# A change to a kernel

A Trainium2 kernel in raw Bass. Each change is traced through the code before it is run; then its result is given, and at the end why.

## The inputs

From the reference program:

~~~python
D_MODEL = 1024
BATCH = 1
SEQ = 256
DEPTH = 2
GRID_W = 64
CTX_LEN = 256
RMS_EPS = 1e-6
N_MOD = 9
FFN_HIDDEN = 2816
GM_GROUPS = 4
GM_WIDTH = 512
GM_CHUNK = 128
DN_HEADS = 4
DN_HEAD_DIM = 128
DN_WIDTH = DN_HEADS * DN_HEAD_DIM
DN_CONV = 5
DN_CHUNK = 64
MLA_HEADS = 8
MLA_NOPE = 64
MLA_ROPE = 32
MLA_QK = MLA_NOPE + MLA_ROPE
MLA_V = 64
MLA_WIDTH = MLA_HEADS * MLA_V
MLA_Q_LORA = 384
MLA_KV_LORA = 256
Q_BLOCK = 128
ROPE_BASE = 10000.0
N_BRANCH = 3
IN_SPLITS = (2 * GM_WIDTH, 3 * DN_WIDTH, DN_WIDTH, 4 * DN_HEADS, MLA_Q_LORA, MLA_KV_LORA + MLA_ROPE, N_BRANCH * D_MODEL)
IN_WIDTH = sum(IN_SPLITS)
kernel_name = 'hybrid_gmlp_deltanet_mla_prefix_dit'
_drawn_inputs = setup_inputs
def setup_inputs(seed: int = 0) -> dict:
    key = jax.random.key(seed)
    keys = iter(jax.random.split(key, 48))
    f32 = jnp.float32
    L, D = DEPTH, D_MODEL
    def nrm(shape, scale):
        return jax.random.normal(next(keys), shape, f32) * scale
    def gain(shape):
        return 1.0 + 0.05 * jax.random.normal(next(keys), shape, f32)
    dt = jnp.exp(jax.random.uniform(next(keys), (L, 2, DN_HEADS), f32, math.log(1e-3), math.log(1e-1)))
    a_log = jnp.log(jax.random.uniform(next(keys), (L, 2, DN_HEADS), f32, 1.0, 16.0))
    return {
        'x': nrm((BATCH, SEQ, D), 1.0),
        'c': nrm((BATCH, D), 1.0),
        'ctx': nrm((BATCH, CTX_LEN, D), 1.0),
        'c_ctx': nrm((D,), 1.0),
        'ada_w': nrm((L, D, N_MOD * D), D ** -0.5),
        'ada_b': nrm((L, N_MOD * D), 0.02),
        'ffn1_norm': gain((L, D)),
        'ffn1_w_gu': nrm((L, D, 2 * FFN_HIDDEN), D ** -0.5),
        'ffn1_w_down': nrm((L, FFN_HIDDEN, D), FFN_HIDDEN ** -0.5),
        'mix_norm': gain((L, D)),
        'w_in': nrm((L, D, IN_WIDTH), D ** -0.5),
        'gm_ln': gain((L, GM_WIDTH)),
        'gm_ws': nrm((L, GM_GROUPS, GM_CHUNK, GM_CHUNK), GM_CHUNK ** -0.5),
        'gm_bs': 1.0 + nrm((L, GM_GROUPS, GM_CHUNK), 0.1),
        'dn_conv': nrm((L, DN_CONV, 3 * DN_WIDTH), DN_CONV ** -0.5),
        'dn_a_log': a_log,
        'dn_dt_bias': jnp.log(jnp.expm1(dt)),
        'dn_out_norm': gain((L, DN_HEAD_DIM)),
        'mla_q_norm': gain((L, MLA_Q_LORA)),
        'mla_w_uq': nrm((L, MLA_Q_LORA, MLA_HEADS * MLA_QK), MLA_Q_LORA ** -0.5),
        'mla_kv_norm': gain((L, MLA_KV_LORA)),
        'mla_w_ukv': nrm((L, MLA_KV_LORA, MLA_HEADS * (MLA_NOPE + MLA_V)), MLA_KV_LORA ** -0.5),
        'mla_qk_norm_q': gain((L, MLA_QK)),
        'mla_qk_norm_k': gain((L, MLA_QK)),
        'w_branch_gm': nrm((L, GM_WIDTH, D), GM_WIDTH ** -0.5),
        'w_branch_dn': nrm((L, DN_WIDTH, D), DN_WIDTH ** -0.5),
        'w_branch_mla': nrm((L, MLA_WIDTH, D), MLA_WIDTH ** -0.5),
        'w_out': nrm((L, D, D), D ** -0.5),
        'ffn2_norm': gain((L, D)),
        'ffn2_w_gu': nrm((L, D, 2 * FFN_HIDDEN), D ** -0.5),
        'ffn2_w_down': nrm((L, FFN_HIDDEN, D), FFN_HIDDEN ** -0.5),
    }
def setup_inputs(seed=0):
    import zlib
    import numpy as np
    out = dict(_drawn_inputs(seed))
    spreads = {}
    factors = {'gm_ln': 3.185,
     'dn_out_norm': 3.54,
     'mla_q_norm': 8.0,
     'mla_kv_norm': 7.604,
     'mla_qk_norm_q': 8.0,
     'mla_qk_norm_k': 8.0}
    for name, (base, spread) in spreads.items():
        noise = np.random.default_rng([zlib.crc32(name.encode()), seed]).standard_normal(out[name].shape)
        drawn = base * np.exp(spread * noise) if base else spread * noise
        out[name] = jnp.asarray(drawn.astype(out[name].dtype))
    for name, factor in factors.items():
        out[name] = (out[name] * factor).astype(out[name].dtype)
    return out
~~~

## The kernel

This version passes the check below. Parts that the changes do not touch are left out, as marked.

~~~python
from contextlib import ExitStack
import numpy as np
import concourse.bass as bass
from concourse import mybir
F32 = mybir.dt.float32
F32R = mybir.dt.float32r
ACT = mybir.ActivationFunctionType
ALU = mybir.AluOpType
AX = mybir.AxisListType
P = 128
D = 1024
DC = D // P
SEQ = 256
CTX = 256
T = SEQ + CTX
DEPTH = 2
FFN = 2816
FC = FFN // P
EPS = 1e-6
GMW = 512
GMC = GMW // P
HEADS = 4
MH = 8
NOPE = 64
ROPE = 32
QK = NOPE + ROPE
LQ = 384
LKV = 256
GRID_W = 64
LEVELS = 7
UNIT = 256
PANEL = 8 * UNIT
RING = 3
HALF = PANEL // 2
HALVES = 3
ADA_PANELS = 36
ADA_FIRST = 8
ADA_PAIR = 2
PAR = {}
# ... lines 40 to 45 left out
NPAR = _at
CST = {}
# ... lines 48 to 52 left out
NCST = _at
def constants():
    c = np.zeros((P, NCST), np.float32)
    def put(name, a, rows=slice(0, P)):
        at, n = CST[name]
        c[rows, at:at + n] = a.reshape(a.shape[0], n)
# ... lines 59 to 93 left out
    def rows(w, cols):
        w = w[:, cols]
        return w.reshape(w.shape[0] // P, P, w.shape[1]).transpose(1, 0, 2)
    def half(a):
        if pending:
            out.append(np.concatenate([pending.pop(), a.reshape(P, -1)], axis=1))
        else:
            pending.append(a.reshape(P, -1))
    def put(*parts):
        assert not pending
        panel = np.zeros((P, PANEL), np.float32)
        at = 0
        for part in parts:
            flat = part.reshape(P, -1)
            panel[:, at:at + flat.shape[1]] = flat
            at += flat.shape[1]
        out.append(panel)
    def chunk(w, c0):
        a = rows(w, slice(c0, c0 + P))
        full = np.zeros((P, 8, P), np.float32)
        full[:, :a.shape[1], :a.shape[2]] = a
        half(full)
    def std(w, c0):
        chunk(w, c0)
        chunk(w, c0 + P)
    def ada_half(l, n):
        p, part = divmod(n, 2)
        half(rows(inp["ada_w"][l][part * 512:(part + 1) * 512], slice(p * UNIT, (p + 1) * UNIT)))
    def ada(l, p):
        ada_half(l, 2 * p)
        ada_half(l, 2 * p + 1)
# ... lines 125 to 194 left out
    def feat(v):
        return v.reshape(-1, P).T
    for l in range(DEPTH):
        def put(name, a, rows=slice(0, P)):
            at, n = PAR[name]
            out[rows, l, at:at + n] = a.reshape(a.shape[0], n)
# ... lines 201 to 212 left out
def modulation_params(inp):
    both = [np.concatenate([inp["ada_b"][l], inp["ffn1_norm"][l], inp["mix_norm"][l], inp["ffn2_norm"][l]])
            for l in range(DEPTH)]
    return np.stack(both).reshape(DEPTH, 96, P).transpose(2, 0, 1)
def panel_kinds():
    out, start = ["split"] * ADA_FIRST, {}
    def ffn(l, f, carry):
        start[l, "gu", f] = len(out)
        out.extend(["split"] * (FC // 2 * (2 + ADA_PAIR * carry)))
        start[l, "down", f] = len(out)
        out.extend(["split"] * (12 + 6 * carry))
# ... lines 224 to 237 left out
KINDS, START = panel_kinds()
N_PANELS = len(KINDS)
def product_owners():
    number, owner = {}, []
    def add(key, who):
        number[key] = len(owner)
        owner.append(who)
# ... lines 245 to 292 left out
def backbone(nc, wts, par_d, cst_d, mod_d, x_d, c_d, out_d, dbg=None):
    number, owner, counts = product_owners()
    split_before = np.cumsum([0] + [k != "raw" for k in KINDS]).tolist()
    with ExitStack() as ctx:
        def sb(name, shape, dt=F32):
            return ctx.enter_context(nc.sbuf_tensor(name, shape, dt))
        def sem(name):
            return ctx.enter_context(nc.semaphore(name))
# ... lines 301 to 317 left out
        SLOT = T * 4
        ARENA = 48 * SLOT
        base = -(-nc.sbuf_base // 32) * 32
        sb("arena", [P, 48 * T])
        def at(name, slot, n, dt=F32):
            return nc.alloc_sbuf_tensor_at(name, [P, n, T], dt, offset=base + slot * SLOT)
# ... lines 324 to 330 left out
        def view(at, n, w=T):
            return work[:, at * T:at * T + n * w].rearrange("p (n w) -> p n w", w=w)
# ... lines 333 to 348 left out
        S = view(16, 2)
        E = view(18, 2)
        EG = view(20, 2)
        att = view(22, 2)
        mt = view(24, 2)
        ml = view(26, 2)
        X = view(28, 2)
        XT = view(30, 2)
        Y = view(32, 2)
        gB = view(34, 2)
        vnew, nwT, kd, kg = mt, X, Y, gB
        vT = view(32, 2)
        acc = view(30, 2)
        CONV = 16 * T
# ... lines 363 to 372 left out
        expa = small[:, 160:168]
        gamc = small[:, 168:176].rearrange("p (d c) -> p d c", c=4)
        egam = small[:, 176:184].rearrange("p (d c) -> p d c", c=4)
        kds = small[:, 184:192].rearrange("p (d c) -> p d c", c=4)
        mx = small[:, 192:196]
        nb = small[:, 196:200]
# ... lines 379 to 385 left out
        bank = [ctx.enter_context(nc.psum_tensor(f"bank{i}", [P, 512], F32)) for i in range(8)]
        def C(name, rows=slice(0, P)):
            at, n = CST[name]
            return cst[rows, at:at + n]
        def par_of(name, a=0, b=None, rows=slice(0, P)):
            at, n = PAR[name]
            return par[rows, at + a:at + (n if b is None else b)]
        ident, ones = C("ident"), C("ones")
        tail = slice(NOPE, QK)
        def heads(ap):
            return ap.rearrange("p (h c) -> p h c", h=HEADS)
        cond_in = sem("cond_in")
        inputs_in = sem("inputs_in")
# ... lines 399 to 443 left out
        att_pt = sem("att_pt")
        att_o = sem("att_o")
        att_y = sem("att_y")
        conv_done = sem("conv_done")
        conv_silu = sem("conv_silu")
        tok_t = sem("tok_t")
        tok_c = sem("tok_c")
        dt_ready = sem("dt_ready")
        dt_ln = sem("dt_ln")
        g_ready = sem("g_ready")
        dpe = [sem(f"delta_product{d}") for d in range(2)]
        dact = [sem(f"delta_act{d}") for d in range(2)]
        ddve = [sem(f"delta_dve{d}") for d in range(2)]
        dpool = [sem(f"delta_pool{d}") for d in range(2)]
        decays_spread = [sem(f"decays_spread{d}") for d in range(2)]
        m_ready = sem("m_ready")
        yb_ready = sem("yb_ready")
        eps_ready = sem("eps_ready")
        act_step = sem("act_step")
        dve_step = sem("dve_step")
        pool_step = sem("pool_step")
        out_done = sem("out_done")
        ATT = [0, 4 * MH]
        S_BANKS = (0, 1, 4, 5)
        class Steps:
            def __init__(self, eng, s):
                self.eng, self.s, self.n = eng, s, 0
            def __call__(self, ins):
                ins.then_inc(self.s, 1)
                self.n += 1
                return self.n
            def wait(self, n=None):
                self.eng.wait_ge(self.s, self.n if n is None else n)
        def unit_plan():
            plan, n, m = {}, 0, 0
            def add(key, k):
                nonlocal n, m
                plan[key] = (n, m, k)
                n += 1
                m += k
# ... lines 484 to 498 left out
        def width(l):
            return T if l + 1 < DEPTH else SEQ
        def halves(nt):
            return [(0, slice(0, SEQ)), (1, slice(SEQ, T))][:nt // SEQ]
        def count_after(q, who):
            return counts[who][q + 1]
        def wait_drained(eng, key):
            q = number[key] if isinstance(key, tuple) else key
            eng.wait_ge(drained[owner[q]], count_after(q, owner[q]))
        def wait_product(eng, key):
            eng.wait_ge(prod, number[key] + 1)
        def bank_of(key):
            return bank[number[key] % 4]
        ORDER = [[2, 3, 0, 1], [3, 2, 1, 0]]
        D_PE, D_ACT, D_DVE, D_POOL = 18, 11, 16, 6
        block = ctx.enter_context(nc.Block())
        def half_source(slot, part):
            at = slot * PANEL + part * HALF
            return ring[:, at:at + HALF]
        class Splits:
            def __init__(self, one):
                self.one, self.n, self.r, self.per = one, 0, 0, 0
            def next(self, count=1):
                for _ in range(count):
                    while self.n < N_PANELS and KINDS[self.n] == "raw":
                        self.n += 1
                    if self.n >= N_PANELS:
                        return
                    self.one(self.n, split_before[self.n], self.r, self.per)
                    self.n += 1
            def past(self, start, half):
                self.upto(START[start] + half // 2 + 2)
            def upto(self, n):
                while self.n < min(n, N_PANELS):
                    if KINDS[self.n] == "raw":
                        self.n += 1
                    else:
                        self.next()
# ... lines 537 to 559 left out
            sp.wait_ge(out_done, 16 * DC)
        @block.gpsimd
        def _(pool):
            pool.memset(eps, EPS).then_inc(eps_ready, 1)
            pool.wait_ge(inputs_in, 16 * (DC + 2))
            for l in range(DEPTH):
                pool.wait_ge(att_y, ATT[l] + width(l) // P * MH)
                for a in (0, 258):
                    last = pool.memset(convin[:, :, :, a:a + 2], 0.0)
                last.then_inc(pads, 1)
                for j in range(4):
                    it = l * 4 + j
                    for n in range(1, LEVELS):
                        for d in range(2):
                            if n == 1:
                                pool.wait_ge(ddve[d], it * D_DVE + 4)
                            elif n == 2:
                                pool.wait_ge(ddve[d], it * D_DVE + 5)
                            else:
                                pool.wait_ge(dpe[d], it * D_PE + 2 + 2 * (n - 2))
                            dst = (ml if n % 2 == 0 else E)[:, d, :]
                            mask = C("level")[:, n * P:(n + 1) * P].unsqueeze(1).to_broadcast([P, HEADS, P])
                            pool.tensor_tensor(heads(dst), heads(mt[:, d, :]), mask, ALU.mult).then_inc(dpool[d], 1)
        @block.scalar
        def _(act):
            step = Steps(act, act_step)
            def round_panel(n, sb, r, per):
                for part in range(2):
                    b = 2 * sb + part
                    if part == 0:
                        act.wait_ge(panel_in[n % RING], 16 * (n // RING + 1) + r * (16 * per // RING))
                    if b >= HALVES:
                        act.wait_ge(half_used, b - HALVES + 1 + r * (2 * per))
                    act.activation(w_hi[:, b % HALVES, :], half_source(n % RING, part), ACT.Copy).then_inc(hi_ready, 1)
            splits = Splits(round_panel)
            def ada_copy(l, p, r=0, per=0):
                g = ADA_PANELS * l + p
                act.wait_ge(ada_product, g + 1 + r * per)
                if g:
                    act.wait_ge(ada_done, g + r * per)
                act.activation(ada_rows[:, :], bank[6][0:4, 0:UNIT], ACT.Copy).then_inc(ada_copied, 1)
            def square(key, k, src, rows=slice(0, P), w=T, buf=sq):
                n, m, _ = units[key]
                m += k
                if m >= 4:
                    act.wait_ge(summed, m - 3)
                act.activation(buf[rows, m % 4, 0:w], src, ACT.Square).then_inc(squares, 1)
            def root(key, size, w=T, rows=slice(0, P)):
                n, m, k = units[key]
                act.wait_ge(summed, m + k)
                if n >= 2:
                    act.wait_ge(scaled, n - 1)
                act.activation(rt[rows, n % 2, 0:w], bank[4 + n % 2][rows, 0:w], ACT.Sqrt, bias=eps[rows, :],
                               scale=1.0 / size).then_inc(roots, 1)
# ... lines 614 to 630 left out
            def ffn(l, f, w, carry):
# ... lines 632 to 636 left out
                def pair(i, loop=None):
                    r = 0 if loop is None else loop
                    more = r * body
                    def rounded(c):
                        act.wait_ge(drained["v"], v0 + 2 * i + c + 1 + 2 * more)
                        dst = flat[:, bass.ds(more * (2 * T) + (2 * i + c) * T, w)] if loop is not None else h_hi[:, 2 * i + c, 0:w]
                        act.activation(dst, sg[:, c, 0:w], ACT.Copy).then_inc(hidden_rounded, 1)
                    def gate(c):
                        act.wait_ge(prod, q0 + 1 + 4 * i + c + 4 * more)
                        if i:
                            act.wait_ge(hidden_ready, h0 + 2 * i + c - 1 + 2 * more)
                        act.activation(sg[:, c, 0:w], bank[(q0 + c) % 4][:, 0:w], ACT.Silu).then_inc(drained["a"], 1)
# ... lines 649 to 700 left out
            for l in range(DEPTH):
# ... lines 702 to 768 left out
                for i in range(nt * MH + 2):
                    if i < nt * MH:
# ... lines 771 to 774 left out
                        if a >= 4:
                            act.wait_ge(att_t, a - 3)
                        act.activation(pr[:, s, keys], bank[S_BANKS[s]][:, keys], ACT.Exp,
                                       scale=QK ** -0.5, bias=nb[:, s:s + 1],
                                       accum_out=rs[:, s:s + 1]).then_inc(att_exp, 1)
# ... lines 780 to 788 left out
                act.wait_ge(par_in, 16 * (l + 1))
                act.activation(t1, t1, ACT.Exp, scale=-1.0)
                act.activation(beta, gab[:, :, 8:16], ACT.Exp, scale=-1.0)
                step(act.activation(expa, par_of("a_log"), ACT.Exp))
                step.wait()
                act.activation(t1, t1, ACT.Ln, bias=ones[:, 0:1]).then_inc(dt_ln, 1)
                def conv_in(c):
                    key = (l, "qkv", c)
                    if c % 2 == 0:
                        splits.upto(START[l, "qkv"] + c // 2 + 2)
                    wait_product(act, key)
                    if 12 * l + c >= 3:
                        act.wait_ge(conv_done, 12 * l + c - 2)
                    act.activation(convin[:, c % 3, :, 2:258],
                                   bank_of(key)[:, :].rearrange("p (s w) -> p s w", s=2),
                                   ACT.Copy).then_inc(drained["a"], 1)
                def conv_out(c):
                    act.wait_ge(conv_done, 12 * l + c + 1)
                    dst = qT[:, c, :] if c < 4 else kT[:, c - 4, :] if c < 8 else vT[:, c % 2, :]
                    if c >= 10:
                        act.wait_ge(tok_t, 8 * l + c - 9)
                    act.activation(dst, acc[:, c % 2, :], ACT.Silu).then_inc(conv_silu, 1)
                def tok_copy(i):
                    act.wait_ge(tok_t, 8 * l + i + 1)
                    dst = (vtok if i < 4 else ktok)[:, :, (i % 4) * P:(i % 4 + 1) * P]
                    act.activation(dst, bank[6][:, :].rearrange("p (t c) -> p t c", t=4),
                                   ACT.Copy).then_inc(tok_c, 1)
                conv_in(0)
# ... lines 817 to 828 left out
                    if i > 0:
                        root((l, "qk", i - 1), 1.0)
                    if 2 <= i <= 5:
                        tok_copy(2 + i)
                    if i >= 5:
                        c = i - 5
                        if c == 1:
                            splits.upto(START[l, "z"] + 2)
                        elif c == 3:
                            splits.upto(START[l, "z"] + 3)
                        wait_product(act, (l, "z", c))
                        act.activation(sq[:, c, 0:w], bank_of((l, "z", c))[:, 0:w], ACT.Silu).then_inc(drained["a"], 1)
                for j in range(4):
                    it = l * 4 + j
                    for d in range(2):
                        A = bank[3 * d]
                        act.wait_ge(ddve[d], it * D_DVE + 1)
                        act.activation(E[:, d, :], E[:, d, :], ACT.Exp).then_inc(dact[d], 1)
                        act.activation(EG[:, d, :], A[:, :], ACT.Exp).then_inc(dact[d], 1)
                        act.wait_ge(ddve[d], it * D_DVE + 2)
                        act.activation(egam[:, d, :], gamc[:, d, :], ACT.Exp)
                        act.activation(kds[:, d, :], kds[:, d, :], ACT.Exp).then_inc(dact[d], 1)
                    for n in range(LEVELS):
                        for d in range(2):
                            act.wait_ge(dpe[d], it * D_PE + (3 if n == 0 else 2 + 2 * n))
                            act.activation((X if n == 0 else Y)[:, d, :], bank[3 * d][:, :],
                                           ACT.Copy).then_inc(dact[d], 1)
                    for d in range(2):
                        act.wait_ge(dpe[d], it * D_PE + 16)
                        act.activation(nwT[:, d, :], bank[3 * d][:, :], ACT.Copy, scale=-1.0).then_inc(dact[d], 1)
                for d in range(2):
                    act.wait_ge(ddve[d], (l * 4 + 4) * D_DVE)
                for i in range(4):
                    square((l, "o", i), 0, yb[:, i, 0:w], w=w, buf=o_sq)
                for i in range(4):
# ... lines 864 to 890 left out
        def _(pe):
            class Weights:
                def __init__(self):
                    self.n, self.part, self.r, self.per = 0, 0, 0, 0
                    self.release, self.left, self.following = None, None, None
                    self.unreported, self.owed, self.count = 0, 0, 0
                def raw(self):
                    n = self.n
                    assert KINDS[n] == "raw"
                    pe.wait_ge(panel_in[n % RING], 16 * (n // RING + 1))
                    self.n += 1
                    self.left, self.release = self.release, None
                    self.following = n % RING
                    self.owed = 0
                    return ring[:, n % RING * PANEL:(n % RING + 1) * PANEL]
# ... lines 906 to 922 left out
                def both(self):
                    assert self.part == 0
                    first = self.half()
                    left, owed = self.left, self.owed
                    second = self.half()
                    self.left, self.owed, self.unreported = left, owed, 2
                    return first, second
                def used(self, ins):
                    self.count += 1
                    if self.left is not None:
                        ins.then_inc(panel_left[self.left], 1)
                        self.left = None
                    elif self.owed and self.count > 1:
                        ins.then_inc(half_used, 1)
                        self.owed -= 1
                    if self.following is not None:
                        self.release, self.following = self.following, None
                    return ins
            weights = Weights()
            def free_bank(key):
                q = number[key]
                if q >= 4:
                    wait_drained(pe, q - 4)
            def product(out, parts, signal):
                for n, (lhsT, rhs) in enumerate(parts):
                    last = weights.used(pe.matmul(out, lhsT, rhs, start=n == 0, stop=n == len(parts) - 1))
                if signal is not None:
                    last.then_inc(signal, 1)
            def split_matmul(out, lhs, rhs, start, stop):
                for n, (a, b) in enumerate(((0, 0), (1, 0), (0, 1))):
                    last = weights.used(pe.matmul(out, lhs[a], rhs[b], start=start and n == 0, stop=stop and n == 2))
                return last
            def ada_turn(l, p, r=0, per=0):
                pe.wait_ge(ada_copied, ADA_PANELS * l + p + 1 + r * per)
                for c in range(2):
                    at = 2 * (2 * p + c)
                    out = bank[7][:, at:at + 2] if isinstance(r, int) else bank[7][:, bass.ds(r * (4 * per) + at, 2)]
                    last = pe.matmul(out, ada_rows[:, c * P:(c + 1) * P], C("fold", slice(0, 4)), start=True,
                                     stop=True)
                last.then_inc(ada_done, 1)
# ... lines 963 to 976 left out
            def sums(key, w=T, buf=sq):
                n, m, count = units[key]
                if n >= 2:
                    pe.wait_ge(roots, n - 1)
                for k in range(count):
                    pe.wait_ge(squares, m + k + 1)
                    pe.matmul(bank[4 + n % 2][:, 0:w], ones, buf[:, (m + k) % 4, 0:w],
                              start=k == 0, stop=k == count - 1).then_inc(summed, 1)
            def std(keys, w, src, ready, base):
                for c, key in enumerate(keys):
                    w2 = weights.half()
                    free_bank(key)
                    for k in range(DC):
                        if ready is not None:
                            pe.wait_ge(ready, base + k + 1)
                        last = split_matmul(bank_of(key)[:, 0:w], [x[:, k, :] for x in w2],
                                            [x[:, k, 0:w] for x in src], k == 0, k == DC - 1)
                    ready = None
                    last.then_inc(prod, 1)
            def head_sum(key, hd, w=T):
                n, m, count = units[key]
                if hd == 0:
                    pe.wait_ge(roots, n - 1)
                pe.wait_ge(squares, m + hd + 1)
                pe.matmul(bank[4 + n % 2][0:32, 0:w], C("pick", slice(0, QK))[:, 31 - hd:63 - hd],
                          sq[0:QK, (m + hd) % 4, 0:w], start=hd == 0, stop=hd == count - 1).then_inc(summed, 1)
            def streamed(outs, w, src, ready, base):
                for c, w2 in enumerate(weights.both()):
                    outs[c] = (outs[c], w2)
                for k in range(DC):
                    pe.wait_ge(ready, base + k + 1)
                    for out, w2 in outs:
                        last = split_matmul(out, [x[:, k, :] for x in w2], [x[:, k, 0:w] for x in src], k == 0,
                                            k == DC - 1)
                        if k == DC - 1:
                            last.then_inc(prod, 1)
# ... lines 1013 to 1096 left out
            for l in range(DEPTH):
# ... lines 1098 to 1157 left out
                def rotate_q(hd):
                    wait_drained(pe, (l, "q_spread", hd))
                    if hd or l:
                        pe.wait_ge(q_ready, MH * l + hd)
                    pe.matmul(bank[6][tail, 0:SEQ], C("rot", tail), qq[tail, hd, 0:SEQ], start=True,
                              stop=True).then_inc(q_rot, 1)
                pe.wait_ge(krw_ready, l + 1)
                pe.wait_ge(scaled, units[(l, "cq")][0] + 1)
                def spread(kind, w):
                    n = units[(l, kind)][0]
                    pe.wait_ge(inverted, 2 * l + 1 + (kind == "q"))
                    for hd in range(MH):
                        key = (l, kind + "_spread", hd)
                        free_bank(key)
                        pe.matmul(bank_of(key)[:, 0:w], ident[0:MH, hd:hd + 1].to_broadcast([MH, P]),
                                  rt[0:MH, n % 2, 0:w], start=True, stop=True).then_inc(prod, 1)
                        if kind == "q" and hd:
                            rotate_q(hd - 1)
# ... lines 1176 to 1189 left out
                for i in range(na + 3):
# ... lines 1191 to 1198 left out
                    if 1 < i <= na + 1:
# ... lines 1200 to 1204 left out
                        for n in range(nk):
                            last = pe.transpose(bank[2 + a % 2][:, n * P:(n + 1) * P], pr[:, a % 4, n * P:(n + 1) * P],
                                                ident)
                        last.then_inc(att_t, 1)
                    if i > 2:
# ... lines 1210 to 1222 left out
                def turn(i, src):
                    if 8 * l + i:
                        pe.wait_ge(tok_c, 8 * l + i)
                    for t in range(4):
                        last = pe.transpose(bank[6][:, t * P:(t + 1) * P], src[:, t * P:(t + 1) * P], ident)
                    last.then_inc(tok_t, 1)
                for p in range(6):
# ... lines 1230 to 1244 left out
                for j in range(4):
                    it = l * 4 + j
                    tiles = [ORDER[d][j] for d in range(2)]
                    def each(what, d):
                        for hd in range(HEADS):
                            last = what(hd, slice(hd * P, (hd + 1) * P), slice(tiles[d] * P, (tiles[d] + 1) * P))
                        last.then_inc(dpe[d], 1)
                    def mm(out, lhsT, rhs, start=True, stop=True):
                        return pe.matmul(out, lhsT, rhs, start=start, stop=stop)
                    for d in range(2):
                        pe.wait_ge(decays_spread[d], it + 1)
                        if it:
                            pe.wait_ge(ddve[d], it * D_DVE - 1)
                        mm(bank[6][:, 4 * d:4 * d + 4], C("upto" if d == 0 else "from"),
                           g[:, tiles[d], 4 * d:4 * d + 4])
                    for d in range(2):
                        A, upto = bank[3 * d], C("upto" if d == 0 else "from")
                        each(lambda hd, c, t: mm(A[:, c], gB[:, d, c], upto), d)
                    for d in range(2):
                        B, K = bank[3 * d + 1], bank[3 * d + 2]
                        if it:
                            pe.wait_ge(ddve[d], it * D_DVE)
                        def pairs(hd, c, t):
                            mm(B[:, c], kT[:, hd, t], kT[:, hd, t])
                            return mm(K[:, c], kT[:, hd, t], qT[:, hd, t])
                        each(pairs, d)
                    for d in range(2):
                        pe.wait_ge(ddve[d], it * D_DVE + 5)
                        pe.wait_ge(dact[d], it * D_ACT + 2)
                        each(lambda hd, c, t: pe.transpose(bank[3 * d][:, c], XT[:, d, c], ident), d)
                    for n in range(1, LEVELS):
                        level = E if n % 2 else ml
                        for d in range(2):
                            pe.wait_ge(dpool[d], it * D_POOL + n)
                            if n == 1:
                                pe.wait_ge(dact[d], it * D_ACT + 4)
                            else:
                                pe.wait_ge(ddve[d], it * D_DVE + 6 + n)
                            each(lambda hd, c, t: mm(bank[3 * d][:, c], level[:, d, c], X[:, d, c]), d)
                        for d in range(2):
                            pe.wait_ge(dact[d], it * D_ACT + 4 + n)
                            def step_z(hd, c, t):
                                if n < LEVELS - 1:
                                    mm(bank[3 * d + 1][:, c], XT[:, d, c], Y[:, d, c])
                                return mm(bank[3 * d + 2][:, c], Y[:, d, c], XT[:, d, c])
                            each(step_z, d)
                    for d in range(2):
                        pe.wait_ge(ddve[d], it * D_DVE + 13)
                        each(lambda hd, c, t: mm(bank[3 * d][:, c], kg[:, d, c], XT[:, d, c]), d)
                    for d in range(2):
                        pe.wait_ge(dact[d], it * D_ACT + 11)
                        def fresh(hd, c, t):
                            last = mm(bank[3 * d + 1][:, c], XT[:, d, c], vtok[:, tiles[d], c], stop=j == 0)
                            if j:
                                last = mm(bank[3 * d + 1][:, c], nwT[:, d, c], S[:, d, c], start=False)
                            return last
                        each(fresh, d)
                    for d in range(2):
                        pe.wait_ge(ddve[d], it * D_DVE + 14)
                        def outs(hd, c, t):
                            last = None
                            if tiles[d] < nt:
                                if j:
                                    mm(bank[3 * d][:, c], S[:, d, c], EG[:, d, c], stop=False)
                                last = mm(bank[3 * d][:, c], vnew[:, d, c], att[:, d, c], start=j == 0)
                            if j < 3:
                                last = mm(bank[3 * d + 2][:, c], kd[:, d, c], vnew[:, d, c])
                            return last
                        each(outs, d)
                for d in range(2):
                    pe.wait_ge(ddve[d], (l * 4 + 4) * D_DVE)
                for c in range(2):
                    sums((l, "o", c), w, o_sq)
# ... lines 1318 to 1350 left out
        def _(dve):
            step = Steps(dve, dve_step)
            tt, ts, stt = dve.tensor_tensor, dve.tensor_scalar, dve.scalar_tensor_tensor
            def rest_of_panel(n, sb, r, per):
                for part in range(2):
                    b = 2 * sb + part
                    dve.wait_ge(hi_ready, b + 1 + r * (2 * per))
                    tt(w_lo[:, b % HALVES, :], half_source(n % RING, part),
                       w_hi[:, b % HALVES, :].bitcast(F32), ALU.subtract).then_inc(
                           panel_left[n % RING] if part else lo_first, 1)
            splits = Splits(rest_of_panel)
            def reciprocal_root(key, w=T, rows=slice(0, P)):
                n = units[key][0]
                r = rt[rows, n % 2, 0:w]
                dve.wait_ge(roots, n + 1)
                step(dve.reciprocal(r, r))
                step.wait()
                return r
# ... lines 1369 to 1382 left out
            def norm(l, i, w):
                n = units[(l, "norm", i)][0]
                r = reciprocal_root((l, "norm", i), w)
                def rest(k):
                    dve.wait_ge(u_rounded, (3 * l + i) * DC + k + 1)
                    for s, cols in halves(w):
                        last = stt(u_lo[:, k, cols], sq[:, k % 4, cols], mods[:, l, 3 * i * DC + k, s:s + 1],
                                   u_hi[:, k, cols].bitcast(F32), ALU.add, ALU.subtract)
                    last.then_inc(mod_done, 1)
                for k in range(DC + 1):
# ... lines 1393 to 1421 left out
            def residual(key, l, i, j, w, norm_key):
                wait_product(dve, key)
                for s, cols in halves(w):
                    last = stt(h[:, j, cols], bank_of(key)[:, cols], mods[:, l, (3 * i + 2) * DC + j, s:s + 1],
                               h[:, j, cols], ALU.mult, ALU.add)
                last.then_inc(drained["v"], 1)
                if norm_key is not None and j < DC - 1:
                    wait_drained(dve, key)
                    square_sum(norm_key, j, units_width[norm_key])
            def ffn(l, f, w, carry):
# ... lines 1432 to 1437 left out
                def pair(i, loop=None):
                    r = 0 if loop is None else loop
                    more = r * body
                    def up(c):
                        dve.wait_ge(prod, q0 + 4 * i + 3 + c + 4 * more)
                        dve.wait_ge(drained["a"], a0 + 2 * i + c + 1 + 2 * more)
                        tt(sg[:, c, 0:w], sg[:, c, 0:w], bank[(q0 + 2 + c) % 4][:, 0:w],
                           ALU.mult).then_inc(drained["v"], 1)
                    def rest(c):
                        if loop is not None:
                            at = more * (2 * T) + (2 * i + c) * T
                            hi, lo = flat_hi[:, bass.ds(at, w)], flat_lo[:, bass.ds(at, w)]
                        else:
                            hi, lo = h_hi[:, 2 * i + c, 0:w], h_lo[:, 2 * i + c, 0:w]
                        dve.wait_ge(hidden_rounded, h0 + 2 * i + c + 1 + 2 * more)
                        tt(lo, sg[:, c, 0:w], hi.bitcast(F32), ALU.subtract).then_inc(hidden_ready, 1)
                    splits.next(2)
                    if carry is not None and i:
# ... lines 1456 to 1484 left out
                for j in range(DC):
# ... lines 1486 to 1488 left out
                    residual((l, "down", f, j), l, 0 if f == 0 else 2, j, w, following)
            def rope(dst, source, at, out_sem):
                tmp = rsin[tail, at, 0:SEQ]
                step(tt(tmp, source, C("sin", tail), ALU.mult))
                step(tt(dst, dst, C("cos", tail), ALU.mult))
                step.wait()
                return tt(dst, dst, tmp, ALU.add).then_inc(out_sem, 1)
            dve.wait_ge(cond_ready, 1)
            tt(c4[:, :, 2:4], cond[:, :, :], c4[:, :, 0:2].bitcast(F32), ALU.subtract).then_inc(c_ready, 1)
            for p in range(ADA_FIRST):
                splits.upto(p + 2)
# ... lines 1500 to 1504 left out
            for l in range(DEPTH):
# ... lines 1506 to 1576 left out
                wait_drained(dve, (l, "k_spread", MH - 1))
                dve.sem_inc(scaled, 1)
                for hd in range(MH):
                    key = (l, "q_spread", hd)
# ... lines 1581 to 1585 left out
                    rope(qq[tail, hd, 0:SEQ], bank[6][tail, 0:SEQ], hd % 2, q_ready)
                dve.sem_inc(scaled, 1)
                splits.upto(START[l, "qkv"] + 1)
                a0 = ATT[l]
# ... lines 1590 to 1617 left out
                step.wait()
                step(stt(g, g, -1.0, expa.unsqueeze(1).to_broadcast([P, 4, 8]), ALU.mult, ALU.mult))
                step(dve.reciprocal(beta, beta))
                step.wait()
                dve.sem_inc(g_ready, 1)
                dve.wait_ge(pads, l + 1)
                for c in range(12):
# ... lines 1625 to 1652 left out
                def per_head(x):
                    return x.unsqueeze(2).to_broadcast([P, HEADS, P])
                for j in range(4):
                    it = l * 4 + j
                    tiles = [ORDER[d][j] for d in range(2)]
                    def spread_decays(j):
                        for d in range(2):
                            dve.tensor_copy(heads(gB[:, d, :]),
                                            per_head(g[:, ORDER[d][j], 4 * d:4 * d + 4])).then_inc(decays_spread[d], 1)
                    if j == 0:
                        spread_decays(0)
                    for d in range(2):
                        A = heads(bank[3 * d][:, :])
                        end = P - 1 if d == 0 else 0
                        dve.wait_ge(dpe[d], it * D_PE + 1)
                        step(dve.tensor_copy(gamc[:, d, :], bank[6][:, 4 * d:4 * d + 4]))
                        step.wait()
                        step(tt(heads(E[:, d, :]), A, per_head(gamc[:, d, :]), ALU.subtract))
                        step(tt(kds[:, d, :], A[:, :, end], gamc[:, d, :], ALU.subtract))
                        step.wait()
                        stt(heads(E[:, d, :]), heads(E[:, d, :]), 0.0,
                            C("not_upto" if d == 0 else "not_from").unsqueeze(1).to_broadcast([P, HEADS, P]),
                            ALU.min, ALU.add).then_inc(ddve[d], 1)
                        dve.wait_ge(ddve[d], it * D_DVE + 1)
                        dve.sem_inc(ddve[d], 1)
                    for d in range(2):
                        dve.wait_ge(dpe[d], it * D_PE + 2)
                        dve.wait_ge(dact[d], it * D_ACT + 1)
                        tt(att[:, d, :], bank[3 * d + 2][:, :], E[:, d, :], ALU.mult).then_inc(ddve[d], 1)
                        step(tt(mt[:, d, :], bank[3 * d + 1][:, :], E[:, d, :], ALU.mult))
                        step.wait()
                        tt(heads(mt[:, d, :]), heads(mt[:, d, :]), per_head(beta[:, tiles[d], 4 * d:4 * d + 4]),
                           ALU.mult).then_inc(ddve[d], 1)
                    for d in range(2):
                        dve.wait_ge(ddve[d], it * D_DVE + 4)
                        step(tt(heads(ml[:, d, :]), heads(mt[:, d, :]),
                                C("level")[:, 0:P].unsqueeze(1).to_broadcast([P, HEADS, P]), ALU.mult))
                        step.wait()
                        tt(heads(XT[:, d, :]), ident.unsqueeze(1).to_broadcast([P, HEADS, P]), heads(ml[:, d, :]),
                           ALU.subtract).then_inc(ddve[d], 1)
                    for d in range(2):
                        end = P - 1 if d == 0 else 0
                        qs = qT[:, :, tiles[d] * P:(tiles[d] + 1) * P]
                        dve.wait_ge(dact[d], it * D_ACT + 3)
                        step(dve.tensor_copy(eL[:, d, :], heads(EG[:, d, :])[:, :, end]))
                        step.wait()
                        tt(heads(EG[:, d, :]), heads(EG[:, d, :]), qs, ALU.mult).then_inc(ddve[d], 1)
                        tt(heads(kg[:, d, :]), heads(ktok[:, tiles[d], :]), per_head(egam[:, d, :]),
                           ALU.mult).then_inc(ddve[d], 1)
                    for n in range(1, LEVELS):
                        for d in range(2):
                            dve.wait_ge(dpe[d], it * D_PE + 3 + 2 * n)
                            if n < LEVELS - 1:
                                step(tt(X[:, d, :], X[:, d, :], bank[3 * d + 1][:, :], ALU.subtract))
                            tt(XT[:, d, :], XT[:, d, :], bank[3 * d + 2][:, :], ALU.subtract).then_inc(ddve[d], 1)
                    for d in range(2):
                        step(tt(heads(kd[:, d, :]), heads(ktok[:, tiles[d], :]), per_head(kds[:, d, :]), ALU.mult))
                        dve.wait_ge(dpe[d], it * D_PE + 17)
                        tt(heads(vnew[:, d, :]), heads(bank[3 * d + 1][:, :]),
                           per_head(beta[:, tiles[d], 4 * d:4 * d + 4]), ALU.mult).then_inc(ddve[d], 1)
                    if j < 3:
                        spread_decays(j + 1)
                    for d in range(2):
                        dve.wait_ge(dpe[d], it * D_PE + 18)
                        t = tiles[d]
                        if t < nt:
                            out = yb[:, :, t * P:(t + 1) * P]
                            o = heads(bank[3 * d][:, :])
                            if j % 2 == 0:
                                dve.tensor_copy(out, o).then_inc(ddve[d], 1)
                            else:
                                tt(out, out, o, ALU.add).then_inc(ddve[d], 1)
                        else:
                            dve.sem_inc(ddve[d], 1)
                    for d in range(2):
                        if j == 3:
                            dve.wait_ge(ddve[d], (it + 1) * D_DVE - 1)
                            dve.sem_inc(ddve[d], 1)
                        elif j:
                            step(tt(heads(S[:, d, :]), heads(S[:, d, :]), per_head(eL[:, d, :]), ALU.mult))
                            step.wait()
                            tt(S[:, d, :], S[:, d, :], bank[3 * d + 2][:, :], ALU.add).then_inc(ddve[d], 1)
                        else:
                            dve.tensor_copy(S[:, d, :], bank[3 * d + 2][:, :]).then_inc(ddve[d], 1)
                    for d in range(2):
                        dve.wait_ge(ddve[d], (it + 1) * D_DVE)
                for i in range(4):
                    if i == 2:
# ... lines 1741 to 1747 left out
                for pair in range(DC // 2):
                    more = l + 1 < DEPTH
                    splits.upto(START[l, "merge", pair] + (5 if more else 3))
                    for b in range(3):
                        for c in range(2):
# ... lines 1753 to 1755 left out
                            m = macc[:, c, 0:w]
                            dst = m if b == 0 else mtmp[:, c, 0:w]
                            tt(dst, sig[:, 2 * b + c, 0:w], bank_of(key)[:, 0:w], ALU.mult).then_inc(drained["v"], 1)
                            if b:
                                wait_drained(dve, key)
# ... lines 1761 to 1768 left out
                    for c in range(2):
                        j = 2 * pair + c
                        dve.wait_ge(m_rounded, DC * l + j + 1)
                        tt(m_lo[:, j, 0:w], macc[:, c, 0:w], m_hi[:, j, 0:w].bitcast(F32),
                           ALU.subtract).then_inc(m_ready, 1)
                if l + 1 < DEPTH:
                    modulations(l + 1, 0)
# ... lines 1776 to 1783 left out
_NAMES = ("wts", "par", "cst", "mod", "x", "c")
def kernel(**inputs):
# ... lines 1786 to 1797 left out
    args = [nc.dram_tensor("in_" + n, arrays[n].shape, F32, kind="ExternalInput").ap() for n in _NAMES]
    args.append(nc.dram_tensor("out", (D, SEQ), F32, kind="ExternalOutput").ap())
# ... lines 1800 to 1803 left out
~~~

## The check

Each version is built for the chip and then run in the instruction-level simulator with its race detector on. The run must end, and the outputs must be finite and agree with the reference within bounds. A version can fail by a data race, a semaphore race, a deadlock, NaN or inf, wrong values, a read of memory that it has not written, or a refusal by the build. The simulator fills memory that was never written with NaN and refuses most reads of bytes that still belong to an earlier tile. The race detector takes semaphore waits and drains, with what follows from them, as order. Queue order serves between TensorE's matmuls and transposes, except in the row-tile case below; on another engine it does not order a compute instruction's write after an earlier compute instruction's read, whatever the distance. It also counts as data races, when nothing orders them, two engines on one PSUM bank and 32-partition quadrant, reads included; two matmuls from different row tiles of one tiling mode into one bank and quadrant; and two Pool instructions in which different Q7 cores both read or both write the same 16 partitions, the cores being counted from each operand's start partition. A wait on an engine's compute instruction covers its earlier compute instructions. Most reads of SBUF or PSUM bytes last written under another tensor's name are refused, padding included.

## Change 1, to the kernel above

~~~diff
--- before.py
+++ after.py
@@ -572,12 +572,12 @@
                     for n in range(1, LEVELS):
                         for d in range(2):
                             if n == 1:
-                                pool.wait_ge(ddve[d], it * D_DVE + 4)
+                                pool.wait_ge(ddve[d], it * D_DVE + 3)
                             elif n == 2:
                                 pool.wait_ge(ddve[d], it * D_DVE + 5)
                             else:
                                 pool.wait_ge(dpe[d], it * D_PE + 2 + 2 * (n - 2))
-                            dst = (ml if n % 2 == 0 else E)[:, d, :]
+                            dst = (ml if n % 2 else E)[:, d, :]
                             mask = C("level")[:, n * P:(n + 1) * P].unsqueeze(1).to_broadcast([P, HEADS, P])
                             pool.tensor_tensor(heads(dst), heads(mt[:, d, :]), mask, ALU.mult).then_inc(dpool[d], 1)
         @block.scalar
@@ -841,10 +841,12 @@
                 for j in range(4):
                     it = l * 4 + j
                     for d in range(2):
-                        A = bank[3 * d]
+                        act.wait_ge(dpe[d], it * D_PE + 1)
+                        act.activation(EG[:, d, :], bank[3 * d][:, :], ACT.Exp).then_inc(dact[d], 1)
+                    for d in range(2):
                         act.wait_ge(ddve[d], it * D_DVE + 1)
                         act.activation(E[:, d, :], E[:, d, :], ACT.Exp).then_inc(dact[d], 1)
-                        act.activation(EG[:, d, :], A[:, :], ACT.Exp).then_inc(dact[d], 1)
+                    for d in range(2):
                         act.wait_ge(ddve[d], it * D_DVE + 2)
                         act.activation(egam[:, d, :], gamc[:, d, :], ACT.Exp)
                         act.activation(kds[:, d, :], kds[:, d, :], ACT.Exp).then_inc(dact[d], 1)
@@ -1269,11 +1271,11 @@
                             return mm(K[:, c], kT[:, hd, t], qT[:, hd, t])
                         each(pairs, d)
                     for d in range(2):
-                        pe.wait_ge(ddve[d], it * D_DVE + 5)
+                        pe.wait_ge(ddve[d], it * D_DVE + 4)
                         pe.wait_ge(dact[d], it * D_ACT + 2)
                         each(lambda hd, c, t: pe.transpose(bank[3 * d][:, c], XT[:, d, c], ident), d)
                     for n in range(1, LEVELS):
-                        level = E if n % 2 else ml
+                        level = ml if n % 2 else E
                         for d in range(2):
                             pe.wait_ge(dpool[d], it * D_POOL + n)
                             if n == 1:
@@ -1668,28 +1670,26 @@
                         step(dve.tensor_copy(gamc[:, d, :], bank[6][:, 4 * d:4 * d + 4]))
                         step.wait()
                         step(tt(heads(E[:, d, :]), A, per_head(gamc[:, d, :]), ALU.subtract))
-                        step(tt(kds[:, d, :], A[:, :, end], gamc[:, d, :], ALU.subtract))
                         step.wait()
                         stt(heads(E[:, d, :]), heads(E[:, d, :]), 0.0,
                             C("not_upto" if d == 0 else "not_from").unsqueeze(1).to_broadcast([P, HEADS, P]),
                             ALU.min, ALU.add).then_inc(ddve[d], 1)
-                        dve.wait_ge(ddve[d], it * D_DVE + 1)
-                        dve.sem_inc(ddve[d], 1)
+                        tt(kds[:, d, :], A[:, :, end], gamc[:, d, :], ALU.subtract).then_inc(ddve[d], 1)
                     for d in range(2):
                         dve.wait_ge(dpe[d], it * D_PE + 2)
-                        dve.wait_ge(dact[d], it * D_ACT + 1)
-                        tt(att[:, d, :], bank[3 * d + 2][:, :], E[:, d, :], ALU.mult).then_inc(ddve[d], 1)
+                        dve.wait_ge(dact[d], it * D_ACT + 2)
                         step(tt(mt[:, d, :], bank[3 * d + 1][:, :], E[:, d, :], ALU.mult))
                         step.wait()
                         tt(heads(mt[:, d, :]), heads(mt[:, d, :]), per_head(beta[:, tiles[d], 4 * d:4 * d + 4]),
                            ALU.mult).then_inc(ddve[d], 1)
-                    for d in range(2):
-                        dve.wait_ge(ddve[d], it * D_DVE + 4)
-                        step(tt(heads(ml[:, d, :]), heads(mt[:, d, :]),
+                        dve.wait_ge(ddve[d], it * D_DVE + 3)
+                        step(tt(heads(XT[:, d, :]), heads(mt[:, d, :]),
                                 C("level")[:, 0:P].unsqueeze(1).to_broadcast([P, HEADS, P]), ALU.mult))
                         step.wait()
-                        tt(heads(XT[:, d, :]), ident.unsqueeze(1).to_broadcast([P, HEADS, P]), heads(ml[:, d, :]),
+                        tt(heads(XT[:, d, :]), ident.unsqueeze(1).to_broadcast([P, HEADS, P]), heads(XT[:, d, :]),
                            ALU.subtract).then_inc(ddve[d], 1)
+                    for d in range(2):
+                        tt(att[:, d, :], bank[3 * d + 2][:, :], E[:, d, :], ALU.mult).then_inc(ddve[d], 1)
                     for d in range(2):
                         end = P - 1 if d == 0 else 0
                         qs = qT[:, :, tiles[d] * P:(tiles[d] + 1) * P]
~~~

### Trace

1. Hunks in the diff's order.
 - Pool: the n == 1 wait falls from `it * D_DVE + 4` to `+ 3`; odd levels now write `ml` and even levels `E`.
 - Scalar: the `EG` exponential moves to a loop of its own before the `E` exponential, waiting on `dpe[d]` at `it * D_PE + 1`; it reads `bank[3 * d]` (banks 0 and 3).
 - Tensor: the transpose waits `ddve[d]` at +4 instead of +5; `level` is swapped to match Pool.
 - Vector: the `kds` write follows the `E` clamp and carries the second `ddve` increment; the wait on `ddve` +1 and its `sem_inc` go. The `dact` wait rises from +1 to +2. `mt` and `XT` come before `att`, and `XT` holds the masked level in place of `ml`. `att` reads `bank[3 * d + 2]` (banks 2 and 5).

2. New counts per trip. `ddve[d]`: 1 `E` clamp, 2 `kds`, 3 `mt`, 4 `XT`, 5 `att`, 6 `EG`, 7 `kg`, 8 to 13 the six `XT` updates, 14 `vnew`, 15 output, 16 state. That is still 16. `dact[d]`: 1 `EG`, 2 `E`, 3 `kds`, 4 `X`, 5 to 10 `Y`, 11 `nwT`, still 11. `dpe[d]`: 1 decay product, 2 `pairs`, 3 transpose, 2+2n and 3+2n per level, then 16, 17, 18. No total drifts, so trip 0, trip 1 and trip 7 all keep their offsets.

3. Pool: is `mt` complete at +3? `mt`'s second product carries increment 3, so yes. At n = 1 the target is `ml`, last read by the tensor engine at level 5 of the previous trip. `mt` at +3 was written after `dpe` +2 of the present trip, and a wait on that matmul covers the earlier ones. At n = 2 the target is `E`, whose readers are `mt` and `att`; the wait on +5 is `att` itself. At n = 3 the wait is `dpe` +4, the level-1 read of `ml`; at n = 6 it is `dpe` +10, the level-4 read of `E`. These close, and `level = ml if n % 2 else E` agrees.

4. Scalar: who last touched the bytes of `EG` when `act.wait_ge(dpe[d], it * D_PE + 1)` passes? For it ≥ 1 the last reader is the tensor engine's `outs` of the previous trip, which precedes the new decay product on that queue; `outs` waited `ddve` at +14, past the vector product into `EG` at 6. At j = 0 the decay product waited on `decays_spread`, an instruction after the earlier vector work. The new wait therefore carries that vector history, and the old `ddve` +1 wait stood no later on those bytes. The `EG` bytes themselves are ordered.

5. The same instruction reads PSUM. Is anything else on bank 0 at that moment? For it = 0, d = 0, Scalar waits `dpe[0] >= 1` and then runs
 `act.activation(EG[:, d, :], bank[3 * d][:, :], ACT.Exp)`.
 Vector waits `dve.wait_ge(dpe[d], it * D_PE + 1)`, the same value, copies `gamc` out of bank 6, waits for its own step, and runs
 `step(tt(heads(E[:, d, :]), A, per_head(gamc[:, d, :]), ALU.subtract))`
 with `A` on bank 0, all 128 partitions. It later reads `A[:, :, end]` for `kds`.

6. Is there an edge between those two engines? Vector's first `dact` wait is `it * D_ACT + 2`, after both directions' `A` reads. Scalar's first `ddve` wait is `it * D_DVE + 1`, after both `EG` exponentials. So neither read of bank 0 waits for the other; the same holds for d = 1 on bank 3. The Trainium skill's PSUM page states that Scalar and Vector on one bank and quadrant at once raise a collision, two reads included, and that colliding readers can get wrong data. In the old order Scalar waited `ddve` +1, and the `A` reads of that direction preceded that increment with a `step.wait()` between, so the conflict was closed there. Now it is open on every trip: at it = 7, d = 1 the pair is `dpe[1] >= 127` on both sides, bank 3.

7. The tensor transpose overwrites `bank[3 * d]` after `ddve` +4 and `dact` +2. Those cover the `E` and `kds` reads (increments up to 2) and the `EG` read (increment 1). It reads `XT`, complete at 4. This place closes.

8. What did the old +5 wait also protect? Formerly `att` was increment 3, so +5 covered its read of bank 2 or 5. Now `att` is 5 and the tensor engine waits only 4. Following it through level n = 1: `dpool[d]` at 1 needs only `ddve` 3; `dact` at 4 is the `X` copy, which waits `dpe` 3; the second loop waits `dact` at 5, the `Y` copy, which waits `dpe` 4. None reaches `ddve` 5.

9. The next write is `mm(bank[3 * d + 2][:, c], Y[:, d, c], XT[:, d, c])`, into bank 2 for d = 0, with
 `tt(att[:, d, :], bank[3 * d + 2][:, :], E[:, d, :], ALU.mult)` possibly still to read it. In Vector's queue `att` for d = 0 even stands after `XT` for d = 1. The transposes, level products and two Scalar copies make the overlap less likely in time, but no semaphore orders it. The first wait that reaches 5 is at n = 2, through Pool (`ddve` +5 before `dpool` 2), after the n = 1 `step_z`. At n = 1 this is a second unordered pair, in which an overwritten query-key product would also spoil `att`. Bank `3 * d + 1` is safe: `mt` reads it and 3 precedes 4.

10. The rest of Vector: `dact` +2 covers the `E` exponential before `mt` and `att`. The wait on `ddve` +3 precedes the `XT` mask, `step.wait()` precedes the in-place subtraction, and `mt` and `XT` sit at separate slots 24 and 30. `kds` reaches Scalar through `ddve` +2; `gamc` was completed by the step wait before `E`. The in-place `EG` product waits `dact` +3, which covers increment 1. These close.

11. Weighing: counts and buffer swaps hold, so no hang is indicated. Two orderings are lost. Ranked first is the Scalar exponential against Vector's subtraction on banks 0 and 3, started by the same `dpe` value from the first trip on with no edge under any schedule. Second is `att` against `step_z` at n = 1 on banks 2 and 5, possible rather than sure in time. The forecast is a data race, reported at the first delta trip as a PSUM bank conflict.

Verdict before the run: it fails with a data race (chance of passing: 3 in 100).

### Result

The version failed with a data race.

~~~text
PsumBankConflict: PSUM bank conflict (core 0): DVE READ(bank0) and the earlier Activation READ(bank0) both use PSUM bank 0, partitions 0-31, and nothing orders them: the earlier instruction is Activation instruction #481 and engine DVE is only synchronized with Activation instructions through #480.
Prior Instruction I-1431 : ACT Activation wait:S[delta_product0]>=1 out=[dt.float32@work_52_set+10240:[[18432, 128], [1, 512]]] in=[dt.float32@bank0_set:[[512, 128], [1, 512]], 0, 1, 0] func=ActivationFunctionType.Exp  update:S[delta_act0]++1
Current Instruction I-16899 : DVE TensorTensor wait:S[dve_step]>=194 out=[dt.float32@work_52_set+9216:[[18432, 128], [1, 512]]] in=[dt.float32@bank0_set:[[512, 128], [1, 512]], dt.float32@small_set+168:[[256, 128], [1, 4], [0, 128]]] op=AluOpType.subtract  update:S[dve_step]++1
~~~

## Trying a fix

Steps 5 and 6 found this fault: Activation instruction #481, released by `delta_product0 >= 1`, and the Vector subtraction carrying `dve_step >= 194` both read bank 0 unordered. A `dact` wait before the subtraction supplies the edge and keeps `EG` first; a second wait closes steps 8 and 9.

~~~diff
--- before.py
+++ after.py
@@ -1286,4 +1286,6 @@
                         for d in range(2):
                             pe.wait_ge(dact[d], it * D_ACT + 4 + n)
+                            if n == 1:
+                                pe.wait_ge(ddve[d], it * D_DVE + 5)
                             def step_z(hd, c, t):
                                 if n < LEVELS - 1:
@@ -1670,4 +1672,5 @@
                         step(dve.tensor_copy(gamc[:, d, :], bank[6][:, 4 * d:4 * d + 4]))
                         step.wait()
+                        dve.wait_ge(dact[d], it * D_ACT + 1)
                         step(tt(heads(E[:, d, :]), A, per_head(gamc[:, d, :]), ALU.subtract))
                         step.wait()
~~~

Increment 1 of `dact[d]` is the `EG` exponential, so both Vector reads of `A` follow it on every trip. That exponential needs only `dpe` +1, so no cycle forms. Increment 5 of `ddve[d]` is `att`, which needs nothing from the level products, so `step_z` can wait for it safely. No count changes. The remaining risk is reuse of `EG` bytes at a layer's first trip, where left-out lines matter; the decay product appears to carry that history. Chance of passing: 90 in 100.

The patched version passed the check.

The run confirms the two waits together; the patched version was not run on a chip. They cure the fault and keep the early `EG` exponential and the late `att`. Given up is the overlap of `EG` with Vector's reads of `A`. The wait at n = 1 also holds the product into `bank[3 * d + 1]`, which did not need it. No run tested that hunk alone, so its need rests on the code.

## Why change 1 failed

The deciding rule is in the check and on the Trainium skill's PSUM page: two engines on one bank and quadrant conflict, reads included. That page measured Scalar and Vector reads colliding with an error and mostly wrong data. In the passing kernel the exponential stood behind `act.wait_ge(ddve[d], it * D_DVE + 1)`, and a `step.wait()` completed both `A` reads before the clamp carried that increment.

The trace in hindsight. The forecast was right, and steps 5 and 6 decided it.

Step 4 is false in "For it ≥ 1 the last reader is the tensor engine's `outs`": `outs` reads `EG` only under `if tiles[d] < nt` and `if j`, so for it = 1 and it = 5 the last reader is Vector's in-place product. If `nt`, set in lines left out, is `width(l) // P`, the same holds for it = 6: the trip before it has tiles 3 and 2, and `nt` is 2 in the last layer. The order still closes through `decays_spread`. For it = 4 the last reader cannot be told from the printed lines, since the lines left out between the layers may reuse the slots of `EG`.

The second fault of steps 8 and 9, `att` against `step_z` at n = 1, follows from the code, but the run of the change stopped earlier and did not show it. The patched version does not have it: under `if n == 1` the tensor engine waits for `ddve` +5, which is `att`, before `step_z`.

To carry over. When a PSUM access is moved to an earlier wait, list every access by another engine to the same bank and 32-partition quadrant, and look for a chain of waits, in either direction, between it and the moved access, counting a read against a read.
